# A change to a kernel

A Trainium2 kernel in Tile. Each change is traced through the code before it is run; then its result is given, and at the end why.

## The inputs

From the reference program:

~~~python
D_MODEL = 2048
BATCH = 1
SEQ = 256
DEPTH = 1
FOX_HEAD_DIM = 128
FOX_WIDTH = D_MODEL // 2
FOX_HEADS = FOX_WIDTH // FOX_HEAD_DIM
RWKV_HEAD_DIM = 64
RWKV_WIDTH = D_MODEL // 2
RWKV_HEADS = RWKV_WIDTH // RWKV_HEAD_DIM
DECAY_LORA = max(32, int(round(D_MODEL ** 0.5 * 1.8 / 32)) * 32)
AAA_LORA = max(32, int(round(D_MODEL ** 0.5 * 1.8 / 32)) * 32)
Q_BLOCK = 128
RMS_EPS = 1e-6
GN_EPS = 64e-5
L2_EPS = 1e-12
FOX_SIZES = (FOX_WIDTH, FOX_WIDTH, FOX_WIDTH, FOX_WIDTH, FOX_HEADS)
RWKV_SIZES = (RWKV_WIDTH, RWKV_WIDTH, RWKV_WIDTH, RWKV_WIDTH, DECAY_LORA, AAA_LORA)
FOX_COLS = sum(FOX_SIZES)
RWKV_COLS = sum(RWKV_SIZES)
IN_COLS = FOX_COLS + RWKV_COLS + 2 * D_MODEL
CHUNK = 64
EPS = 1e-6
CONV_WIDTH = 1024
CONV_K = 3
MLA_HEADS = 16
Q_LORA = 512
KV_LORA = 512
QK_NOPE = 128
QK_ROPE = 64
V_HEAD = 128
MLA_WIDTH = MLA_HEADS * V_HEAD
ROPE_THETA = 10000.0
MEM_TOKENS = 256
MEM_HEADS = 4
MEM_HEAD_DIM = 256
MEM_WIDTH = MEM_HEADS * MEM_HEAD_DIM
def setup_inputs(seed=0):
    out = dict(first_inputs(seed))
    for name, value in second_inputs(seed + 1).items():
        if name != "x":
            out[name + "_2"] = value
    return out
def setup_inputs(seed=0):
    import zlib
    import numpy as np
    out = dict(_drawn_inputs(seed))
    spreads = {}
    factors = {'rwkv_w2': 8.0,
     'rwkv_a0': 5.337,
     'rwkv_k_k': 4.762,
     'rwkv_k_a': 3.73,
     'rwkv_r_k': 4.365,
     'rwkv_ln_w': 4.186,
     'rwkv_ln_b': 8.0,
     'norm_g_2': 4.478,
     'mla_q_norm_g_2': 40.998,
     'mla_kv_norm_g_2': 50.559,
     'mla_qn_nope_g_2': 40.382,
     'mla_qn_rope_g_2': 58.968,
     'mla_kn_nope_g_2': 48.071,
     'mla_kn_rope_g_2': 61.665,
     'mem_norm_g_2': 36.639,
     'mem_qn_g_2': 42.091,
     'mem_kn_g_2': 46.526}
    for name, (base, spread) in spreads.items():
        noise = np.random.default_rng([zlib.crc32(name.encode()), seed]).standard_normal(out[name].shape)
        drawn = base * np.exp(spread * noise) if base else spread * noise
        out[name] = __import__('jax').numpy.asarray(drawn.astype(out[name].dtype))
    for name, factor in factors.items():
        out[name] = (out[name] * factor).astype(out[name].dtype)
    return out
~~~

## The kernel

This version passes the check below. Parts that the changes do not touch are left out, as marked.

~~~python
import math
from contextlib import ExitStack
import numpy as np
import concourse.bass as bass
import concourse.tile as tile
from concourse import mybir
from concourse._compat import with_exitstack
F32 = mybir.dt.float32
F32R = mybir.dt.float32r
I32 = mybir.dt.int32
AF = mybir.ActivationFunctionType
ALU = mybir.AluOpType
AX = mybir.AxisListType
PSUM = bass.MemoryType.PSUM
DRAM = bass.MemoryType.DRAM
NEG = -1.0e30
def _tiles(start, n):
    return [[(start + 128 * i, 128)] for i in range(n)]
def weight_groups():
    g = []
    def add(name, src, k, tiles, tm=False):
        g.append({"name": name, "src": src, "kt": k // 128, "tiles": tiles, "tm": tm})
# ... lines 23 to 50 left out
    def conv(b):
        for i, nm in enumerate(("cg", "cu", "cb", "cz")):
            add(f"{nm}{b}", w, 2048, _tiles((0, 2048, 1024, 3072)[i] + 512 * b, 4), tm=True)
    def heads(h):
        if h % 2 == 0:
            add(f"qr{h // 2}", "w_uq_2", 512,
                [[(192 * (8 * (h // 2) + 2 * i + e) + 128, 64) for e in range(2)] for i in range(4)])
        add(f"qn{h}", "w_uq_2", 512, [[(192 * (4 * h + i), 128)] for i in range(4)])
        add(f"kn{h}", "w_ukv_2", 512, [[(256 * (4 * h + i), 128)] for i in range(4)])
        add(f"kv{h}", "w_ukv_2", 512, [[(256 * (4 * h + i) + 128, 128)] for i in range(4)], tm=True)
    def gated(gate, start, proj, src, k, j):
        add(f"{gate}{j}", w, 2048, _tiles(start + 512 * j, 4), tm=True)
        add(f"{proj}{j}", src, k, _tiles(512 * j, 4), tm=True)
# ... lines 64 to 101 left out
        for i, t in enumerate(e["tiles"]):
# ... lines 103 to 109 left out
PARAMS = [
# ... lines 111 to 115 left out
PCOL = {}
# ... lines 117 to 120 left out
NPAR = _o
def pack_params(inp):
    def flat(n):
        return np.asarray(inp[n]).reshape(-1)
    mix = flat("rwkv_shift_mix")
    zeros = np.zeros(128, np.float32)
    def padded(v):
        return np.concatenate([v, zeros[:128 - len(v)]])
    fb = np.zeros(128, np.float32)
    fb[96:104] = flat("fox_forget_bias")
    v = {
# ... lines 132 to 137 left out
        "qr_g": np.tile(flat("mla_qn_rope_g_2"), 2), "kn_g": flat("mla_kn_nope_g_2"),
        "kr_g": np.tile(flat("mla_kn_rope_g_2"), 2), "mem_g": flat("mem_norm_g_2"),
# ... lines 140 to 145 left out
CONSTS = [("ident", 128), ("invf", 1), ("sgn", 1), ("rmask", 128), ("cmask", 256)]
CCOL = {}
# ... lines 148 to 151 left out
NCON = _o
NCON2 = CCOL["rmask"][0]
def make_consts():
# ... lines 155 to 162 left out
    v = {
        "ident": np.eye(128), "rmask": rmask * 1.0, "cmask": np.concatenate([np.zeros((128, 128)), causal], 1),
        "invf": np.tile(inv, 4)[:, None], "sgn": np.where(s < 32, -1.0, 1.0)[:, None]
# ... lines 166 to 170 left out
SELS = [("e64", 224), ("e128", 224), ("blk", 128), ("cen", 128), ("row", 8)]
SCOL = {}
# ... lines 173 to 176 left out
NSEL = _o
def make_selectors():
    p = np.arange(128)
    x = np.arange(224) - 96
    e64 = x[None, :] // 16 == p[:, None] // 64
    e128 = np.tile(x // 32 == 0, (128, 1))
    blk = (p[:, None] // 64) == (p[None, :] // 64)
    row = (p[:, None] % 32 == np.arange(8)[None, :]) & (p[:, None] < 64)
    return np.concatenate([e64, e128, blk, np.eye(128) - blk / 64.0, row], 1).astype(np.float32)
@with_exitstack
def hybrid_kernel(ctx: ExitStack, tc: tile.TileContext, io, out):
    nc = tc.nc
    TE, ACT, DVE, POOL = nc.tensor, nc.scalar, nc.vector, nc.gpsimd
    clock = {"pe": 0.0, "dve": 0.0, "act": 0.0}
    def fsz(ap):
        n = 1
        for s in ap.shape[1:]:
            n *= s
        return n
    def tt(o, a, b, op):
        clock["dve"] += CD + fsz(o) / 960.0
        DVE.tensor_tensor(out=o, in0=a, in1=b, op=op)
    def mul(o, a, b):
        tt(o, a, b, ALU.mult)
    def add(o, a, b):
        tt(o, a, b, ALU.add)
    def sub(o, a, b):
        tt(o, a, b, ALU.subtract)
    def ts(o, a, s1, op0, s2=None, op1=None):
        clock["dve"] += CD + fsz(o) / 1920.0
        if op1 is None:
            DVE.tensor_scalar(out=o, in0=a, scalar1=s1, scalar2=None, op0=op0)
        else:
            DVE.tensor_scalar(out=o, in0=a, scalar1=s1, scalar2=s2, op0=op0, op1=op1)
    def stt(o, a, s, b, op0, op1):
        clock["dve"] += CD + fsz(o) / 960.0
        DVE.scalar_tensor_tensor(out=o, in0=a, scalar=s, in1=b, op0=op0, op1=op1)
    def vcopy(o, a):
        clock["dve"] += CD + fsz(o) / 1920.0
        DVE.tensor_copy(o, a)
    def red(o, a, op):
        clock["dve"] += CD + fsz(a) / 960.0
        DVE.tensor_reduce(out=o, in_=a, axis=AX.X, op=op)
    def act(o, a, f, scale=1.0, bias=None, accum=None):
        clock["act"] += CA + fsz(o) / 1200.0
        kw = {}
        if bias is not None:
            kw["bias"] = bias
        if accum is not None:
            kw["accum_out"] = accum
        ACT.activation(out=o, in_=a, func=f, scale=scale, **kw)
    def acopy(o, a, scale=1.0):
        act(o, a, AF.Copy, scale=scale)
    def mm(o, l, r, start=True, stop=True):
        n = fsz(o)
        clock["pe"] += max(PEF + n / 2400.0, 0.109) if l.dtype == F32R else max(n / 600.0, fsz(l) / 1200.0)
        TE.matmul(o, lhsT=l, rhs=r, start=start, stop=stop)
    cpool = ctx.enter_context(tc.tile_pool(name="const", bufs=1))
    wpool = ctx.enter_context(tc.tile_pool(name="wts", bufs=4))
    apool = ctx.enter_context(tc.tile_pool(name="acts", bufs=NA4))
    spool = ctx.enter_context(tc.tile_pool(name="small", bufs=NB1))
    gpool = ctx.enter_context(tc.tile_pool(name="gps", bufs=5, space=PSUM))
    ppool = ctx.enter_context(tc.tile_pool(name="sps", bufs=3, space=PSUM))
    dpool = ctx.enter_context(tc.tile_pool(name="scr", bufs=1, space=DRAM))
    serial = [0]
    def nm(s):
        serial[0] += 1
        return f"{s}_{serial[0]}"
    def a4(name, dt=F32):
        return apool.tile([128, 4, 256], dt, name=nm(name), tag="a4")
    def b1(name, dt=F32, shape=(128, 256)):
        return spool.tile(list(shape), dt, name=nm(name), tag="b1")
    def b2(name, dt=F32):
        return spool.tile([128, 512], dt, name=nm(name), tag="b2", bufs=NB2)
    def tiny(name, n):
        return spool.tile([128, n], F32, name=nm(name), tag="tiny", bufs=8)
    def bank(name):
        return ppool.tile([128, 512], F32, name=nm(name), tag="s")
    par = cpool.tile([128, NPAR], F32, name="par")
    con = cpool.tile([128, NCON2], F32, name="con")
    con1 = cpool.tile([128, NCON - NCON2], F32, name="con1", tag="early_late2")
    xt = [a4("xt") for _ in range(4)]
    nc.scalar.dma_start(out=par, in_=io["params"])
    def pc(n, i=0, k=1, p0=0, p1=128):
        o = PCOL[n][0]
        return par[p0:p1, o + i:o + i + k]
    def cc(n, p0=0, p1=128, c0=0, c1=None):
        o, w = CCOL[n]
        t, o = (con, o) if o < NCON2 else (con1, o - NCON2)
        return t[p0:p1, o + c0:o + (w if c1 is None else c1)]
    def sel(n, c0, c1, p1=128):
        return conr[0:p1, SCOL[n] + c0:SCOL[n] + c1]
    conr = cpool.tile([128, NSEL], F32R, name="conr")
    ones_r = conr[:, SCOL["e128"] + 96:SCOL["e128"] + 97].to_broadcast([128, 128])
    one1 = cpool.tile([128, 1], F32, name="one1")
    DVE.memset(one1, 1.0)
    ones = one1.to_broadcast([128, 128])
    ssq = bank("ssq")[:, :256]
    for _ in range(NWARM):
        TE.matmul(ssq, lhsT=ones, rhs=one1.to_broadcast([128, 256]), start=True, stop=True)
    omm = cpool.tile([128, 34], F32, name="omm")
    hw0 = cpool.tile([128, 8], F32, name="hw0")
    ha0 = cpool.tile([128, 8], F32, name="ha0")
    ka2 = cpool.tile([128, 8], F32, name="ka2")
    oka = cpool.tile([128, 8], F32, name="oka")
    qns = cpool.tile([128, 2], F32, name="qns")
    mqs = cpool.tile([128, 2], F32, name="mqs")
    def derive_params():
        mu0 = PCOL["mu_r"][0]
        ts(omm, par[:, mu0:mu0 + 34], -1.0, ALU.mult, 1.0, ALU.add)
        ts(hw0, pc("w0", 0, 8), 0.5, ALU.mult)
        ts(ha0, pc("a0", 0, 8), 0.5, ALU.mult)
        ts(ka2, pc("k_a", 0, 8), 0.5, ALU.mult)
        ts(oka, pc("k_a", 0, 8), -0.5, ALU.mult, 1.0, ALU.add)
        ts(qns, par[:, PCOL["qn_g"][0]:PCOL["qn_g"][0] + 2], 192.0 ** -0.5, ALU.mult)
        ts(mqs, pc("mqn_g", 0, 2), 256.0 ** -0.5, ALU.mult)
    MU = {"r": ("mu_r", 0), "kr": ("mu_kr", 8), "vr": ("mu_vr", 16), "zb": ("mu_zb", 24), "wd": ("mu_wd", 32), "ad": ("mu_ad", 33)}
    groups, nblk = weight_groups()
    byname = {e["name"]: e for e in groups}
    st = {"dma": 0, "conv": 0}
    raw_t, hi_t, lo_t = {}, {}, {}
    def block_at(i):
        if i >= 12:
            return i
        return 4 + 2 * (i // 3) + i % 3 - 1 if i % 3 else i // 3
    def half(p):
        return slice(512 * p, 512 * p + 512)
    def dma_to(n):
        while st["dma"] < min(n, nblk):
            i = st["dma"]
            j = block_at(i)
            raw_t[j] = wpool.tile([128, 1024], F32, name=nm("raw"), tag="raw", bufs=NRAW)
            x = i // 3
            if i == 0:
                for p in range(2):
                    nc.scalar.dma_start(out=xt[0][:, 2 * p:2 * p + 2, :], in_=io["xT"][:, 2 * p:2 * p + 2, :])
                    nc.sync.dma_start(out=raw_t[j][:, half(p)], in_=io["W"][j, :, half(p)])
            else:
                if i % 3 == 0 and x < 4:
                    nc.sync.dma_start(out=xt[x], in_=io["xT"][:, 4 * x:4 * x + 4, :])
                if i == 12:
                    nc.sync.dma_start(out=lw2f[0:96, :], in_=io["w2"])
                    nc.sync.dma_start(out=la2f[0:96, :], in_=io["a2"])
                nc.sync.dma_start(out=raw_t[j], in_=io["W"][j])
            st["dma"] += 1
    def conv_to(n):
        while st["conv"] < min(n, nblk):
            i = st["conv"]
            j = block_at(i)
            dma_to(i + 1)
            hi_t[j] = wpool.tile([128, 1024], F32R, name=nm("whi"), tag="hi", bufs=NHI)
            lo_t[j] = wpool.tile([128, 1024], F32R, name=nm("wlo"), tag="lo", bufs=NHI)
            for p in ([half(0), half(1)] if i == 0 else [slice(0, 1024)]):
                acopy(hi_t[j][:, p], raw_t[j][:, p])
                sub(lo_t[j][:, p], raw_t[j][:, p], hi_t[j][:, p].bitcast(F32))
            del raw_t[j]
            st["conv"] += 1
            dma_to(i + 1 + NRAW)
    pace = {'m': MARGIN[0], 's': SLACK[0]}
    jobs = []
    class Job:
        def __init__(self, gen):
            self.gen, self.done, self.soft, self.ready = gen, False, False, 0.0
        def step(self):
            before = dict(clock)
            try:
                self.soft = next(self.gen) == SOFT
            except StopIteration:
                self.done = True
            for e in ("dve", "act"):
                if clock[e] > before[e]:
                    self.ready = max(self.ready, clock[e] + HOP)
        def waits(self):
            return self.done or (not self.soft and clock["pe"] < self.ready)
    forced = [False]
    def lag(n=LAG):
        t = clock["pe"] + n
        while clock["pe"] < t and not forced[0]:
            yield
    def spawn(gen):
        j = Job(gen)
        jobs.append(j)
        return j
    def finish(*js):
        forced[0] = True
        while any(not j.done for j in js):
            for j in js:
                if not j.done:
                    j.step()
        forced[0] = False
        jobs[:] = [j for j in jobs if not j.done]
    def busy():
        return max(clock["dve"], clock["act"]) > clock["pe"] + pace['m']
    def pump():
        for e in ("dve", "act"):
            clock[e] = max(clock[e], clock["pe"] - pace['s'])
        for j in list(jobs[:MAXJOBS]):
            for _ in range(NSTEP):
                if busy() or j.waits():
                    break
                j.step()
                if not j.soft:
                    break
        jobs[:] = [j for j in jobs if not j.done]
    def gemm(name, pairs, evac):
        e = byname[name]
        cols, per, kt, base, nt = e["cols"], e["per"], e["kt"], e["off"], len(e["tiles"])
        step = 1
        acc = None
        for b0 in range(0, e["nb"], step):
            bl = list(range(base + b0, base + min(b0 + step, e["nb"])))
            conv_to(bl[-1] + 1)
            conv_to(bl[-1] + 1 + AHEAD)
            ks = [(b, i, (b - base) * per + i) for b in bl for i in range(per)]
            if acc is None:
                acc = [gpool.tile([128, 512], F32, name=nm(f"acc.{name}"), tag="g") for _ in range(2 if e["tm"] else nt)]
            for q in sorted({k // 4 for _, _, k in ks}):
                if (q, id(pairs[q][0])) in making:
                    finish(making.pop((q, id(pairs[q][0]))))
            if e["tm"]:
                for t in range(2):
                    for b, i, k in ks:
                        wh = hi_t[b][:, i * cols:(i + 1) * cols]
                        wl = lo_t[b][:, i * cols:(i + 1) * cols]
                        ah = pairs[k // 4][0][:, k % 4, 128 * t:128 * t + 128]
                        al = pairs[k // 4][1][:, k % 4, 128 * t:128 * t + 128]
                        mm(acc[t], ah, wh, start=k == 0, stop=False)
                        mm(acc[t], ah, wl, start=False, stop=False)
                        mm(acc[t], al, wh, start=False, stop=k == kt - 1)
                        if i == per - 1:
                            pump()
                    if ks[-1][2] == kt - 1:
                        evac(t, acc[t])
            else:
                for c in range(nt):
                    o = acc[c][:, :256]
                    for b, i, k in ks:
                        s = i * cols + 128 * c
                        wh, wl = hi_t[b][:, s:s + 128], lo_t[b][:, s:s + 128]
                        ah, al = pairs[k // 4][0][:, k % 4, :], pairs[k // 4][1][:, k % 4, :]
                        mm(o, wh, ah, start=k == 0, stop=False)
                        mm(o, wh, al, start=False, stop=False)
                        mm(o, wl, ah, start=False, stop=k == kt - 1)
                    if ks[-1][2] == kt - 1:
                        evac(c, o)
                    pump()
            for b in bl:
                del hi_t[b], lo_t[b]
    making = {}
    def tm4(t):
        return t.rearrange("p a b -> p (a b)").rearrange("p (t c) -> p t c", t=2)
    def to_pair(x, pair, gain=None):
        for i in range(2):
            ps = bank("tr").rearrange("p (c t) -> p c t", c=2)
            for c in range(2):
                for t in range(2):
                    o = 256 * i + 128 * c
                    TE.transpose(ps[:, c, 128 * t:128 * t + 128], in_=x[:, t, o:o + 128], identity=cc("ident"))
                    clock["pe"] += 0.11
            yield
            if gain is None:
                split(ps, pair[0][:, 2 * i:2 * i + 2, :], pair[1][:, 2 * i:2 * i + 2, :])
            else:
                for c in range(2):
                    k = 2 * i + c
                    acopy(pair[0][:, k, :], ps[:, c, :], scale=gain(k))
                    stt(pair[1][:, k, :], ps[:, c, :], gain(k), pair[0][:, k, :].bitcast(F32), ALU.mult, ALU.subtract)
            yield
    def make_pair(q, x, pair):
        making[q, id(pair[0])] = spawn(to_pair(x, pair))
    def split(src, hi, lo):
        acopy(hi, src)
        sub(lo, src, hi.bitcast(F32))
    def mm2(o, l, hi, lo, start=True, stop=True):
        mm(o, l, hi, start=start, stop=False)
        mm(o, l, lo, start=False, stop=stop)
    def new_pair(name):
        return a4(name + "h", F32R), a4(name + "l", F32R)
    def claim(t):
        DVE.memset(t[:, 0, 0:1].bitcast(F32) if t.dtype != F32 else t[:, 0, 0:1], 0.0)
        return t
    def out4(name, dt=F32):
        return claim(a4(name, dt))
    def out_pair(name):
        return tuple(claim(t) for t in new_pair(name))
    def rsqrt(x, y, t, g):
        ts(t.bitcast(I32), x.bitcast(I32), 1, ALU.logical_shift_right)
        ts(y.bitcast(I32), t.bitcast(I32), -1.0, ALU.mult, float(0x5F3759DF), ALU.add)
        yield SOFT
        mul(t, y, y)
        mul(t, t, x)
        yield SOFT
        ts(g, t, 0.375, ALU.mult, -1.25, ALU.add)
        mul(g, g, t)
        yield SOFT
        stt(y, g, 1.875, y, ALU.add, ALU.mult)
        mul(t, y, y)
        yield SOFT
        mul(t, t, x)
        ts(t, t, -0.5, ALU.mult, 1.5, ALU.add)
        yield SOFT
        mul(y, y, t)
    def run(gen):
        for _ in gen:
            pass
    def rs512(x, n=512):
        y, t, g = b2("rsy"), b2("rst"), b2("rsg")
        yield from rsqrt(x, y[:, :n], t[:, :n], g[:, :n])
        rs512.out = y[:, :n]
    def head_rs(sq, which, scale, eps, op=ALU.add):
        ps = bank("hs")[:, :256]
        hi, lo = a4("sqh", F32R), a4("sql", F32R)
        split(sq, hi, lo)
        yield
        for c in range(4):
            pick = sel(("e64", "e128")[which], 96 - 32 * c, 224 - 32 * c)
            mm2(ps, pick, hi[:, c, :], lo[:, c, :], c == 0, c == 3)
        yield
        del hi, lo
        ms, y, t, g = b1("hms"), b1("hy"), b1("ht"), b1("hg")
        ts(ms, ps, scale, ALU.mult, eps, op)
        yield from rsqrt(ms, y, t, g)
        d = dpool.tile([8, 256], F32, name=nm("hd"), tag="hd", bufs=4)
        out = a4("hr")
        if which:
            POOL.dma_start(out=d[0:4, :], in_=y[0:128:32, :])
            POOL.dma_start(out=out, in_=d[0:4, :].unsqueeze(0).to_broadcast([128, 4, 256]))
        else:
            POOL.dma_start(out=d, in_=y[0:128:16, :])
            for e in range(2):
                POOL.dma_start(out=out[64 * e:64 * e + 64, :, :], in_=d[e:8:2, :].unsqueeze(0).to_broadcast([64, 4, 256]))
        head_rs.out = out
        yield from lag(2 * LAG)
    lw2 = a4("lw2")
    la2 = a4("la2")
    lw2f = lw2.rearrange("p a b -> p (a b)")
    la2f = la2.rearrange("p a b -> p (a b)")
    dma_to(NRAW)
    def fold(sq, r, i):
        add(sq[:, 0:2, :], sq[:, 0:2, :], sq[:, 2:4, :])
        if i:
            add(r, r, sq[:, 0, :])
            add(r, r, sq[:, 1, :])
        else:
            add(r, sq[:, 0, :], sq[:, 1, :])
    def sumsq_start(tiles):
        ps = bank("ssq")
        r = b1("sqr")
        for i, x in enumerate(tiles):
            sq = a4("sq")
            act(sq, x, AF.Square)
            fold(sq, r, i)
            yield
        mm(ps[:, :256], ones, r)
        sumsq_start.out = ps[:, :256]
    def mean_rsqrt(ps, n, eps):
        ms = b1("ms")
        ts(ms, ps, 1.0 / n, ALU.mult, eps, ALU.add)
        y = b1("rsn")
        t, g = b1("t"), b1("g")
        yield from rsqrt(ms, y, t, g)
        mean_rsqrt.out = y
    def norm_pairs(tiles, gain, rs, name, pairs):
        for i, x in enumerate(tiles):
            f = a4("nf")
            for c in range(4):
                stt(f[:, c, :], x[:, c, :], gain(4 * i + c), rs, ALU.mult, ALU.mult)
            p = new_pair(name)
            split(f, p[0], p[1])
            pairs.append(p)
            yield
    xg = []
    r0 = b1("sqr")
    def start_tile(i):
        x = xt[i]
        p = new_pair("xg")
        xg.append(p)
        for cs in ((range(2), range(2, 4)) if i == 0 else (range(4),)):
            for c in cs:
                acopy(p[0][:, c, :], x[:, c, :], scale=pc("norm_gain", 4 * i + c))
            for c in cs:
                stt(p[1][:, c, :], x[:, c, :], pc("norm_gain", 4 * i + c), p[0].bitcast(F32)[:, c, :], ALU.mult,
                    ALU.subtract)
            if cs[0] == 0:
                conv_to(3 * i + 1)
    def start_squares(i):
        sq = a4("sq")
        act(sq, xt[i], AF.Square)
        fold(sq, r0, i)
    def shifted(dst, ps, key, c, p1=128):
        name, o = MU[key]
        acopy(dst, ps, scale=omm[0:p1, o + c:o + c + 1])
        stt(dst[:, 1:256], ps[:, 0:255], pc(name, c, 1, 0, p1), dst[:, 1:256], ALU.mult, ALU.add)
    lora = {}
    h = []
    rkv = {}
    def evac_shift(key, b):
        t = out4(key)
        rkv[key, b] = t
        def f(c, ps):
            shifted(t[:, c, :], ps, key, 4 * b + c)
        return f
    def evac_scaled(key, b):
        t, xs = out4(key), out4("xs")
        rkv[key, b] = t
        def f(c, ps):
            mul(xs[:, c, :], ps, rs)
            shifted(t[:, c, :], xs[:, c, :], key, 4 * b + c)
        return f
    acc_l = [bank("lora")[:, :256] for _ in range(2)]
    acc_r = [gpool.tile([128, 512], F32, name=nm("acc.r0"), tag="g")[:, :256] for _ in range(4)]
    for b in range(4):
# ... lines 589 to 599 left out
        for acc, cols, blocks in ((acc_l, 256, [b]), (acc_r, 512, [4 + 2 * b, 5 + 2 * b])):
            per = 1024 // cols
            for c, o in enumerate(acc):
# ... lines 603 to 610 left out
                if b == 3:
                    if cols == 256:
# ... lines 613 to 615 left out
                        shifted(lora[key], lr[:, c, :], key, 0)
                    else:
                        evac(c, o)
            for j in blocks:
                del hi_t[j], lo_t[j]
    del ssq, r0
    def start_job():
        yield from norm_pairs(xt, lambda c: pc("norm_gain", c), rs, "h", h)
        xt.clear()
    j0 = spawn(start_job())
    TH = [a4("TH") for _ in range(2)]
    TA = [a4("TA") for _ in range(2)]
    cneg = cpool.tile([128, 256], F32R, name="cneg", tag="early_late")
    ctm = cpool.tile([128, 16], F32, name="ctm")
# ... lines 630 to 681 left out
    YB = [None, None]
    def rwkv_job(b):
# ... lines 684 to 688 left out
        LW = a4("LW")
# ... lines 690 to 694 left out
        LC = a4("LC")
# ... lines 696 to 707 left out
        KK, SQ = a4("KK"), a4("SQ")
# ... lines 709 to 716 left out
        AR = [a4("AR").rearrange("p a b -> p (a b)").rearrange("p (u k s) -> p u k s", u=8, k=2) for _ in range(2)]
        BK = [a4("BK").rearrange("p a b -> p (a b)").rearrange("p (u k s) -> p u k s", u=8, k=2) for _ in range(2)]
# ... lines 719 to 725 left out
        AV = a4("AV")
# ... lines 727 to 751 left out
        BV = a4("BV")
# ... lines 753 to 762 left out
        BT = [a4("BT").rearrange("p a b -> p (a b)").rearrange("p (u k) -> p u k", u=8) for _ in range(2)]
        SV = [a4("SV").rearrange("p a b -> p (a b)").rearrange("p (u k s) -> p u k s", u=8, k=2) for _ in range(2)]
# ... lines 765 to 786 left out
        GG = []
        Ld = dpool.tile([2, 2, 16, 32, 32], F32, name=nm("Ld"), tag="Ld", bufs=2)
# ... lines 789 to 808 left out
        LB = flat(W1)[0:64, :].rearrange("p (s t) -> p s t", s=32)
        XB = flat(W2)[0:64, :].rearrange("p (t c) -> p t c", t=32)
        XT = flat(W2)[64:128, :].rearrange("p (c t) -> p c t", c=32)
# ... lines 812 to 814 left out
        YF = a4("YF").rearrange("p a b -> p (a b)").rearrange("p (u t) -> p u t", u=16)
        POOL.memset(YF, 0.0)
        yield from lag()
        for j in range(31):
            n, w = 31 - j, j + 1
            TM = b1("TM")[0:64, 0:n * w].rearrange("p (i c) -> p i c", i=n)
# ... lines 821 to 825 left out
        Xd = dpool.tile([2, 2, 16, 32, 32], F32, name=nm("Xd"), tag="Xd", bufs=2)
        Yd = dpool.tile([2, 2, 16, 32, 32], F32, name=nm("Yd"), tag="Yd", bufs=2)
        POOL.dma_start(out=Xd.rearrange("a b u s t -> (a b u) (s t)"), in_=flat(W2)[0:64, :])
        POOL.dma_start(out=Yd.rearrange("a b u s t -> (a b u) (s t)"), in_=flat(W2)[64:128, :])
        XA = b2("XA").rearrange("p (u c) -> p u c", u=16)
# ... lines 831 to 847 left out
        UA = b2("UA").rearrange("p (u c) -> p u c", u=16)
# ... lines 849 to 866 left out
        ZL = a4("ZL").rearrange("p a b -> p (a b)").rearrange("p (u v) -> p u v", u=16)
# ... lines 868 to 877 left out
        S = None
        for c in range(4):
            u_of = lambda j: 4 * j + c
            Z = ZL[:, c:16:4, :]
# ... lines 882 to 900 left out
            for i in range(2):
                for hh in range(2):
                    o = SV[i][hs[hh], c:8:4, hh, :]
                    if hh:
                        vcopy(o, sa[hs[hh], 2 * i:2 * i + 2, :])
                    else:
                        acopy(o, sa[hs[hh], 2 * i:2 * i + 2, :])
            yield
# ... lines 909 to 921 left out
            if c < 3:
                S = b1("S").rearrange("p (j v) -> p j v", j=4)
                pcb = pch.rearrange("p (j c) -> p j c", c=4)[:, :, c:c + 1].to_broadcast([128, 4, 64])
                if S_old is None:
                    mul(S, sp, pcb)
                else:
                    add(S, sp, S_old)
                    mul(S, S, pcb)
# ... lines 930 to 933 left out
        CE, SQ = a4("CE"), a4("SQ")
# ... lines 935 to 957 left out
    def evac_q(b):
        t = out4("fq")
        fq[b] = t
        return lambda c, ps: acopy(t[:, c, :], ps, scale=128.0 ** -0.5)
    def evac_copy(d, b, name):
        t = out4(name)
        d[b] = t
        return lambda c, ps: acopy(t[:, c, :], ps)
    def evac_tm(d, b, name):
        def f(t, ps):
            if t not in d:
                d[t] = a4(name).rearrange("p a b -> p (a b)")
            acopy(d[t][:, 512 * b:512 * b + 512], ps)
        return f
    def silu2(dst, ps):
        t = b1("th")
        act(t, ps, AF.Tanh, scale=0.5)
        stt(dst, t, 1.0, ps, ALU.add, ALU.mult)
    def evac_silu(d, b, name):
        t = out4(name)
        d[b] = t
        return lambda c, ps: silu2(t[:, c, :], ps)
# ... lines 980 to 993 left out
    def fox_job(b):
# ... lines 995 to 997 left out
        for i in range(4):
# ... lines 999 to 1020 left out
            PT = b2("PT")
# ... lines 1022 to 1036 left out
    def rwkv_second():
        finish_inline = jr0
        while not finish_inline.done:
            yield
        yield from rwkv_job(1)
    jr1 = spawn(rwkv_second())
    jf = []
    def evac_v(b):
        t4 = out4("fv").rearrange("p a b -> p (a b)")
        fv[b] = t4
        return lambda t, ps: acopy(t4[:, 512 * t:512 * t + 512], ps)
# ... lines 1048 to 1054 left out
    def evac_zb(b):
        t = out4("szb")
        szb[b] = t
        def f(c, ps):
            d = b1("zb")
            shifted(d, ps, "zb", 4 * b + c)
            silu2(t[:, c, :], d)
        return f
# ... lines 1063 to 1065 left out
    def gate(d):
        g = tm4(out4("gate"))
        d["g"] = g
        return lambda t, ps: act(g[:, t, :], ps, AF.Tanh, scale=0.5)
    gt = {}
    MF = []
# ... lines 1072 to 1100 left out
        def evac_pr(t, ps, mf=MF[j], g=gb[j]):
            x = b2("pr")
            stt(x, g[:, t, :], 1.0, ps, ALU.add, ALU.mult)
            add(mf[:, t, :], mf[:, t, :], x)
# ... lines 1105 to 1111 left out
    def mem_job():
        mt = []
        for i in range(4):
            t = a4("mt")
            POOL.dma_start(out=t, in_=io["memT"][:, 4 * i:4 * i + 4, :])
            mt.append(t)
        yield
        yield
        yield from sumsq_start(mt)
        yield from mean_rsqrt(sumsq_start.out, 2048.0, 1e-6)
        yield from norm_pairs(mt, lambda c: pc("mem_g", c), mean_rsqrt.out, "memn", memn)
# ... lines 1123 to 1128 left out
    def x1_sums(j, x):
        g = tm4(a4("x1g"))
        XG.append(g)
        for t in range(2):
            mul(g[:, t, :], x[:, t, :], fg[j // 2][:, j % 2, :])
            act(b2("sq1"), x[:, t, :], AF.Square, accum=sums[:, 0, t, j:j + 1])
            yield
            act(b2("sq2"), g[:, t, :], AF.Square, accum=sums[:, 1, t, j:j + 1])
        yield
# ... lines 1138 to 1142 left out
        def evac_x1(t, ps, x=x):
            stt(x[:, t, :], ps, 0.5, x[:, t, :], ALU.mult, ALU.add)
# ... lines 1145 to 1148 left out
    xbd = [dpool.tile([128, 2, 512], F32, name=nm("xbd")) for _ in range(4)]
# ... lines 1150 to 1199 left out
    cos, sin = cpool.tile([128, 256], F32, name="cos"), cpool.tile([128, 256], F32, name="sin")
# ... lines 1201 to 1246 left out
    KRh = cpool.tile([128, 256], F32R, name="KRh", tag="early_late")
    KRl2 = cpool.tile([128, 2, 256], F32R, name="KRl", tag="early_late2")
# ... lines 1249 to 1319 left out
        def evac_cb(t, ps):
            finish(jc)
            mul(g[:, t, :], g[:, t, :], ps)
# ... lines 1323 to 1325 left out
        def evac_cz(t, ps):
            x = b2("cz")
            act(x, ps, AF.Tanh, scale=0.5)
            stt(x, x, 1.0, ps, ALU.add, ALU.mult)
            stt(g[:, t, :], x, 0.5, g[:, t, :], ALU.mult, ALU.mult)
        gemm(f"cz{b}", h2, evac_cz)
        make_pair(b, g, p)
    lo = {}
    qr, qn, kn, kv = {}, {}, {}, {}
    def nope_norm(t, gain):
        sq = a4("nsq")
        act(sq, t, AF.Square)
        yield
        yield from head_rs(sq, 1, 1.0 / 128.0, 1e-6)
        stt(t, t, gain, head_rs.out, ALU.mult, ALU.mult)
        yield
    def mla_job(g):
        qt, kt_, o = qn[g], kn[g], a4("mo")
        lo[g] = o
        yield from nope_norm(qt, qns[:, 0:1])
        yield from nope_norm(kt_, pc("kn_g"))
        for i in range(4):
            hd = 4 * g + i
            q, k = qt[:, i, :], kt_[:, i, :]
            qro = qr[hd // 8][hd % 2][:, (hd % 8) // 2, :]
            ps = bank("ls")
            outs = [ps[:, 0:128], ps[:, 128:384]]
            for t, w in enumerate(outs):
                mm(w, q[:, 128 * t:128 * t + 128], k[:, 0:128 + 128 * t], start=t == 0, stop=False)
            for t, w in enumerate(outs):
                for x in (KRh, KRl[hd % 2]):
                    mm(w, qro[:, 128 * t:128 * t + 128], x[:, 0:128 + 128 * t], start=False, stop=t == 1 and x is not KRh)
            yield
            DVE.memset(ps[0:64, 64:128], NEG)
            DVE.memset(ps[0:64, 320:384], NEG)
            clock["dve"] += 0.5
            sm = b2("sm")
            parts = [sm[:, 0:128], sm[:, 128:384]]
            yield from softmax_rows([ps[:, 0:128], ps[:, 128:384]], parts, None)
            pt = bank("lpt")
            for j in range(3):
                TE.transpose(pt[:, 128 * j:128 * j + 128], in_=sm[:, 128 * j:128 * j + 128], identity=cc("ident"))
                clock["pe"] += 0.11
            yield
            PT = b2("PT")
            acopy(PT[:, 0:384], pt[:, 0:384])
            yield
            po = bank("lpo")
            v0, v1 = kv[g][:, 128 * i:128 * i + 128], kv[g][:, 512 + 128 * i:640 + 128 * i]
            mm(po[:, 0:128], v0, PT[:, 0:128])
            mm(po[:, 128:256], v0, PT[:, 128:256], start=True, stop=False)
            mm(po[:, 128:256], v1, PT[:, 256:384], start=False, stop=True)
            yield
            acopy(o[:, i, :], po[:, 0:256])
        del qn[g], kn[g], kv[g]
    jq = {}
    def q_rope_all(g):
        t = qr.pop(g)
        sq = a4("rsq")
        act(sq, t, AF.Square)
        yield
        yield from head_rs(sq, 0, 1.0 / 64.0, 1e-6)
        stt(t, t, qns[:, 1:2], head_rs.out, ALU.mult, ALU.mult)
        yield
        yield from rotate(t, 4, t)
        yield
        qr[g] = []
        for e in range(2):
            p, o = slice(64 * e, 64 * e + 64), slice(64 - 64 * e, 128 - 64 * e)
            x = a4("qro", F32R)
            acopy(x[p, :, :], t[p, :, :])
            sub(x[o, :, :], t[p, :, :], x[p, :, :].bitcast(F32))
            qr[g].append(x)
            yield
    def mla_seq(g, after):
        while any(not j.done for j in after):
            yield
        yield from mla_job(g)
    prev = []
    def head_groups(g):
        if g % 2 == 0:
            gemm(f"qr{g // 2}", lat["cq"], evac_copy(qr, g // 2, "qr"))
            jq[g // 2] = spawn(q_rope_all(g // 2))
        gemm(f"qn{g}", lat["cq"], evac_copy(qn, g, "qn"))
        gemm(f"kn{g}", lat["ckv"], evac_copy(kn, g, "kn"))
        t4 = out4("kv").rearrange("p a b -> p (a b)")
        kv[g] = t4
        gemm(f"kv{g}", lat["ckv"], lambda t, ps: acopy(t4[:, 512 * t:512 * t + 512], ps))
        prev.append(spawn(mla_seq(g, [jq[g // 2]] + prev[-1:])))
    mq, szm, om = {}, {}, []
    def mem_attn():
        yield from mem_norm(mq, lambda c: mqs[:, c:c + 1])
        for b in range(2):
            p = new_pair("om")
            for e in range(2):
                hd = 2 * b + e
                ps = bank("ms")
                for t in range(2):
                    for c in range(2):
                        mm(ps[:, 256 * t:256 * t + 256], mq[b][:, 2 * e + c, 128 * t:128 * t + 128], mk[b][:, 2 * e + c, :],
                           start=c == 0, stop=c == 1)
                    yield
                sm = b2("msm")
                parts = [sm[:, 0:256], sm[:, 256:512]]
                yield from softmax_rows([ps[:, 0:256], ps[:, 256:512]], parts, None)
                pt = bank("mpt")
                for mt in range(2):
                    for t in range(2):
                        o = 256 * mt + 128 * t
                        TE.transpose(pt[:, o:o + 128], in_=sm[:, 256 * t + 128 * mt:256 * t + 128 * mt + 128],
                                     identity=cc("ident"))
                        clock["pe"] += 0.11
                yield
                PT = b2("mPT")
                acopy(PT, pt)
                yield
                po = bank("mpo")
                for c in range(2):
                    for mt in range(2):
                        mm(po[:, 256 * c:256 * c + 256], mv[mt][:, 256 * hd + 128 * c:256 * hd + 128 * c + 128],
                           PT[:, 256 * mt:256 * mt + 256], start=mt == 0, stop=mt == 1)
                    yield
                of = b2("mof").rearrange("p (a b) -> p a b", a=2)
                cs = slice(2 * e, 2 * e + 2)
                stt(of, po.rearrange("p (a b) -> p a b", a=2), 0.5, szm[b][:, cs, :], ALU.mult, ALU.mult)
                split(of, p[0][:, cs, :], p[1][:, cs, :])
                yield
            om.append(p)
    MG = []
    def evac_gated(j):
        if j == len(MG):
            m0 = tm4(out4("mg"))
            MG.append(m0)
            return lambda t, ps: stt(m0[:, t, :], gt["g"][:, t, :], 1.0, ps, ALU.add, ALU.mult)
        mg = MG[j]
        def f(t, ps):
            x = b2("ga")
            stt(x, gt["g"][:, t, :], 1.0, ps, ALU.add, ALU.mult)
            add(mg[:, t, :], mg[:, t, :], x)
        return f
    for b in range(2):
        gemm(f"mq{b}", h2, evac_copy(mq, b, "mq"))
    for b in range(2):
        gemm(f"mz{b}", h2, evac_silu(szm, b, "szm"))
    finish(*jl2)
    finish(*jk)
    ja = spawn(mem_attn())
    head_groups(0)
    conv_groups(0)
    head_groups(1)
    conv_groups(1)
    finish(ja)
    mq.clear(), mk.clear(), mv.clear(), szm.clear()
    for j in range(4):
        gemm(f"gm{j}", h2, gate(gt))
        gemm(f"mo{j}", om, evac_gated(j))
        if j == 0:
            head_groups(2)
    om.clear()
    for j in range(4):
        gemm(f"gc{j}", h2, gate(gt))
        gemm(f"co{j}", oc, evac_gated(j))
        if j == 0:
            head_groups(3)
            lat.clear()
    oc.clear()
    finish(*prev)
    ol = []
    for j in range(4):
        p = out_pair("ol")
        ol.append(p)
        def evac_lz(c, ps, p=p, j=j):
            t = b1("lz")
            silu2(t, ps)
            stt(t, t, 0.5, lo[j][:, c, :], ALU.mult, ALU.mult)
            split(t, p[0][:, c, :], p[1][:, c, :])
        gemm(f"lz{j}", h2, evac_lz)
    lo.clear()
    mg = []
    for j in range(4):
        gemm(f"gl{j}", h2, gate(gt))
        p = out_pair("mg")
        mg.append(p)
        gemm(f"lo{j}", ol, evac_gated(j))
        make_pair(j, MG[j], p)
    MG.clear()
    ol.clear()
    h2.clear()
    def evac_out(j):
        x = tm4(a4("xo"))
        nc.gpsimd.dma_start(out=x, in_=xbd[j])
        def f(t, ps):
            stt(x[:, t, :], ps, 0.5, x[:, t, :], ALU.mult, ALU.add)
            nc.sync.dma_start(out=out[128 * t:128 * t + 128, 512 * j:512 * j + 512], in_=x[:, t, :])
        return f
    for j in range(4):
        gemm(f"w2{j}", mg, evac_out(j))
NWARM = 5
MAGIC = 12582912.0
TWO_PI = (6.28125, 0.0019350051879882812, 3.0199159819567e-07)
NA4, NB1, NB2 = 33, 7, 5
NRAW, NHI, AHEAD = 4, 4, 3
MARGIN, SLACK = (1.5, 0), (1.5, 1)
MAXJOBS, NSTEP = 3, 6
CD, CA, PEF = 0.15, 0.17, 0.0133
LAG, HOP = 5, 0.0
SOFT = 1
def kernel(**inputs):
    import concourse.bacc as bacc
    from concourse.bass_utils import run_bass_kernel_spmd
    a = {k: np.asarray(v) for k, v in inputs.items()}
    def channel_major(v):
        return np.ascontiguousarray(v.reshape(256, 16, 128).transpose(2, 1, 0))
    arrays = {
        "xT": channel_major(a["x"]),
        "xtm": np.ascontiguousarray(a["x"].reshape(2, 128, 4, 512).transpose(1, 2, 0, 3)),
        "fng": np.ascontiguousarray(np.broadcast_to(a["final_norm_gain"].reshape(1, 2048), (128, 2048))),
        "cwt": np.ascontiguousarray(np.broadcast_to(
            a["conv_w_2"].reshape(3, 2, 512).transpose(1, 0, 2)[None], (128, 2, 3, 512))),
        "memT": channel_major(a["mem_2"]),
        "pos": np.ascontiguousarray(np.broadcast_to(a["positions_2"].reshape(1, 256), (128, 256))),
        "params": pack_params(a),
        "consts": make_consts(),
        "selectors": make_selectors(),
        "w2": np.ascontiguousarray(a["rwkv_w2"].reshape(96, 1024)),
        "a2": np.ascontiguousarray(a["rwkv_a2"].reshape(96, 1024)),
        "W": pack_weights(a),
    }
    nc = bacc.Bacc("TRN2", target_bir_lowering=False, num_devices=1)
    io = {n: nc.dram_tensor(f"in_{n}", v.shape, mybir.dt.from_np(v.dtype), kind="ExternalInput").ap()
          for n, v in arrays.items()}
    out = nc.dram_tensor("out_tm", (256, 2048), F32, kind="ExternalOutput").ap()
    with tile.TileContext(nc, schedule_with_timeline_sim=True) as tc:
        hybrid_kernel(tc, io, out)
    r = run_bass_kernel_spmd(nc, [{f"in_{n}": v for n, v in arrays.items()}], core_ids=[0])
    return np.asarray(r.results[0]["out_tm"]).reshape(1, 256, 2048)
~~~

## The check

Each version is built for the chip and then run in the instruction-level simulator with its race detector on. The run must end, and the outputs must be finite and agree with the reference within bounds. A version can fail by a data race, a semaphore race, a deadlock, NaN or inf, wrong values, a read of memory that it has not written, or a refusal by the build. The simulator fills memory that was never written with NaN and refuses most reads of bytes that still belong to an earlier tile. Tile gives a tile its slot at its first write; tiles of one tag take their slots in the order in which the code first writes them, while other ready work may be reordered; a deadlock over slots is found when the kernel is built.

## Change 1, to the kernel above

~~~diff
--- before.py
+++ after.py
@@ -1523,8 +1523,8 @@
 NWARM = 5
 MAGIC = 12582912.0
 TWO_PI = (6.28125, 0.0019350051879882812, 3.0199159819567e-07)
-NA4, NB1, NB2 = 33, 7, 5
-NRAW, NHI, AHEAD = 4, 4, 3
+NA4, NB1, NB2 = 31, 7, 5
+NRAW, NHI, AHEAD = 4, 5, 4
 MARGIN, SLACK = (1.5, 0), (1.5, 1)
 MAXJOBS, NSTEP = 3, 6
 CD, CA, PEF = 0.15, 0.17, 0.0133
~~~

### Trace

1. Hunk by hunk. `NA4` 33 → 31: pool `acts`, tag `a4`, `[128,4,256]` tiles of 4096 bytes per partition. `NHI` 4 → 5: tags `hi` and `lo` in `wts`, 4096 bytes each. `AHEAD` 3 → 4: only the second `conv_to` in `gemm`. `NRAW`, PSUM pools and semaphores are untouched.

2. Space. `acts` loses 2 × 4096 = 8192 bytes per partition. `hi` and `lo` gain one slot each, 8192 bytes. The net is zero, so the allocation total does not grow and this cannot cause an out-of-space refusal.

3. Can the deeper lookahead exhaust `hi`/`lo`? In `gemm` at block n, `conv_to(n + 1 + AHEAD)` converts through block n+4. Blocks n..n+4 are five tiles against `NHI` = 5. On the next trip, n+5 takes the slot of n, whose matmuls are already written; `del hi_t[b], lo_t[b]` follows them. Closed. At the end, `min(n, nblk)` caps it.

4. Can raw tiles block? `conv_to` calls `dma_to(i + 1)`, converts i, then calls `dma_to(i + 1 + NRAW)`: blocks i+1..i+4 occupy four slots, with block i's readers already written. Unchanged by the hunk. Closed.

5. Do 31 `a4` slots suffice? A slot is returned only after its tile's last access. If first writes in code order need a 32nd tile while 31 still have accesses later in the code, no slot can come free. The stretch to count is after `head_groups(2)`, called at `j == 0` of the `gm`/`mo` loop.

6. Long-lived tiles there:
 - `h2` feeds k = 2048 gemms through `pairs[k // 4]`: 4 pairs, 8 tiles, read until `gl3`.
 - `om`: `om.append(p)` for two b, 4 tiles, read until `mo3`.
 - `oc`: k = 1024, 2 pairs, 4 tiles, read by `co0`..`co3`.
 - `lat["cq"]`, `lat["ckv"]`: k = 512, one pair each, 4 tiles, read again by `head_groups(3)`.
 - `MG[0]`: 1, read in `lo0` and by the `make_pair` after it.

 Sum: 21. The creation lines of `h2`, `oc` and `lat` are partly left out; the printed indexing `[:, k % 4, ...]` fits the `new_pair` shape.

7. Head tiles. `mla_seq(2, [jq[1]] + prev[-1:])` starts only after job 1 is done, so `lo[0]` and `lo[1]` are written, and `evac_lz` reads them much later: +2, 23. `qn[2]`, `kn[2]`, `kv[2]` are live: +3, 26. `jq[1]` has finished, so `qr[1]` holds two `qro` tiles: +2, 28.

8. Is a gate tile live too? `spawn(mla_seq(...))` is the last line of `head_groups(2)`, and the next statement is `gemm(f"gm{j}", h2, gate(gt))` with j = 1. Its argument runs `out4("gate")`, whose `claim` memsets the tile before `gemm` can pump any job. It is read in `mo1`. +1, 29.

9. `nope_norm` then does `sq = a4("nsq")`, written by Square: 30. `head_rs` allocates `hi, lo`; `split` writes `hi`: 31, then `sub(lo, src, ...)` first-writes `lo` while `sq` and `hi` are still needed: 32. The old limit of 33 held this; 31 does not.

10. Could the job run late enough to miss this overlap? Only if it waited past `mo3`, when `om` ends. `pump()` is called through every block of `gm1`, `mo1`, `gm2`, and so on; by the `mm` clock formula a `gm` gemm of 96 matmuls of 512 columns is about 22 units, against lags of 2 × `LAG` = 10 in the rope job. Starting after `mo3` is implausible. Even in `mo1`, `MG[1]` makes it one more.

11. Could reordering free a slot? The blocked `lo` needs a release. `sq` is held by that very `sub`; `hi` by the later `mm2`. The gate needs `mo1`'s evacuation, which writes `MG[1]`, a later `a4` first write. `om` needs `mo3`, behind further gates. `lat` needs `head_groups(3)`. `qn`, `kn`, `kv` and `qro` need the same blocked job. The circle closes.

12. Other stretches, such as `mem_attn` beside `conv_groups`, or `rwkv_job`, may be tight as well, but their deciding lines are partly left out. The final `gl`/`lo` stretch holds at most 8 + 8 + 8 + 4 + 1 = 29 and fits.

13. Weighing: weight buffering and space close. The `a4` shortage of 32 against 31 follows from printed lines, given the pairs inferred in step 6. The forecast is a slot deadlock, found as the kernel is built, before any simulated value.

Verdict before the run: it deadlocks (chance of passing: 8 in 100).

### Result

The version deadlocked.

~~~text
DeadlockException: Deadlock detected!
Tile sql_2361_14360 (needed by I-14362, InstTensorTensor from kernel.py::198) is waiting for a slot of tag 'a4' of pool 'acts' (bufs=31); all of that tag's slots are held by ckvh_1654_10368, ckvl_1655_10369, cqh_1614_10078, cql_1615_10079, h2h_1422_8745, h2h_1433_8816, h2h_1441_8881, h2h_1449_8940, h2l_1423_8746, h2l_1434_8817, h2l_1442_8882, h2l_1450_8941, kn_2296_14036, kv_2309_14114, mg_2248_13779, mg_2348_14321, mo_1894_11934, mo_2088_12941, nsq_2355_14344, och_1974_12327, och_2168_13351, ocl_1975_12328, ocl_2169_13352, omh_1842_11675, omh_1900_11965, oml_1843_11676, oml_1901_11966, qn_227 [cut]
Tile acc.gm3_2431_14708 (needed by I-14715, InstMatmult from kernel.py::233) is waiting for a slot of tag 'g' of pool 'gps' (bufs=5); all of that tag's slots are held by acc.gm2_2376_14436, acc.gm2_2377_14437, acc.gm3_2430_14707, acc.mo2_2413_14620, acc.mo2_2414_14621.
Tile whi_2432_14721 (needed by I-14723, InstActivation from kernel.py::227) is waiting for a slot of tag 'hi' of pool 'wts' (bufs=5); all of that tag's slots are held by whi_2410_14614, whi_2415_14638, whi_2420_14661, whi_2423_14679, whi_2427_14701.
Tile raw_2434_14725 (needed by I-14726, InstDMACopy from kernel.py::320) is waiting for a slot of tag 'raw' of pool 'wts' (bufs=4); all of that tag's slots are held by raw_2417_14642, raw_2422_14665, raw_2425_14683, raw_2429_14705.
If the tiles on a line above must be live at the same time, raise bufs= for their tag or give some of them another tag.
  line 1558, in kernel: with tile.TileContext(nc, schedule_with_timeline_sim=True) as tc:
~~~

## Trying a fix

Step 9 found it: `sql_2361_14360`, written by InstTensorTensor, is the 32nd `a4` tile against bufs=31; the list is cut after `qn_227`. `gate` is absent where the sorted list would show it; `mg_2348` counts instead. Restore `NA4`; pay its 8192 bytes from `raw`, keeping DMA points.

~~~diff
--- before.py
+++ after.py
@@ -313,7 +313,7 @@
                     nc.sync.dma_start(out=raw_t[j][:, half(p)], in_=io["W"][j, :, half(p)])
             else:
-                if i % 3 == 0 and x < 4:
-                    nc.sync.dma_start(out=xt[x], in_=io["xT"][:, 4 * x:4 * x + 4, :])
-                if i == 12:
+                if i % 3 == 1 and x < 3:
+                    nc.sync.dma_start(out=xt[x + 1], in_=io["xT"][:, 4 * x + 4:4 * x + 8, :])
+                if i == 10:
                     nc.sync.dma_start(out=lw2f[0:96, :], in_=io["w2"])
                     nc.sync.dma_start(out=la2f[0:96, :], in_=io["a2"])
@@ -1524,6 +1524,6 @@
 MAGIC = 12582912.0
 TWO_PI = (6.28125, 0.0019350051879882812, 3.0199159819567e-07)
-NA4, NB1, NB2 = 31, 7, 5
-NRAW, NHI, AHEAD = 4, 5, 4
+NA4, NB1, NB2 = 33, 7, 5
+NRAW, NHI, AHEAD = 2, 5, 4
 MARGIN, SLACK = (1.5, 0), (1.5, 1)
 MAXJOBS, NSTEP = 3, 6
~~~

`a4` returns to 33, and `NHI` 5 with `AHEAD` 4 stays. Two fewer `raw` slots free 8192 bytes, so the total equals the original kernel's. Each raw slot still frees at its conversion. Loads of `xt` and `lw2` move two blocks earlier, matching the shorter prefetch, so their place in code order holds. The risk is that earlier conversions shift the job clocks and raise an `a4` peak past 33; that seems unlikely. Chance of passing: 82 in 100.

The patched version passed the check.

The build and the run pass, though not on a chip. The patch cures the fault: `a4` has its 33 slots again, and `NHI` 5 with `AHEAD` 4 stays. It gives up the lower `NA4` and half of the `raw` prefetch, 4 blocks down to 2. The earlier `xt` and `lw2` loads were run only together with the smaller `NRAW`, so the run proves neither alone. Nor does it show that 32 slots would be too few.

## Why change 1 failed

The rule, from the statement of Tile under the check, is that the tiles of one tag take their slots in code order of first write. A tile written later in the code cannot step past a refused one to let a holder's last reader run. `om` therefore stays held: `mo3` lies behind gate claims that come after `lo` in that order. Before the change, 33 slots left room for the residual.

On a chip. The build stops while the instructions are being ordered, so no program exists and nothing reaches a chip.

The trace in hindsight. Step 9 decided it, and its total of 32 stands. Step 11 is false where it says of the gate: "writes `MG[1]`, a later `a4` first write". `out4("mg")` claims that tile before the `mo1` gemm, ahead of `nsq` and `lo`, so the `mo1` gate can be read and released. Steps 8 and 9 count that gate in the place that `MG[1]` takes. With both, demand is 33 in code order and falls to 32 once the gate is read.

Step 5 is too strong for the same reason: an access later in the code holds a slot only if it cannot run without the blocked tile or a tile of that tag first written after it.

Step 6 inferred the `h2`, `oc` and `lat` pairs partly from left-out lines; the named holders settle it. Step 10 guessed when the job runs; the serial numbers place it before `mo3`. The doubts of step 12 did not stop this build first, and the patched version, with 33 slots, met no such jam.

To carry over. When a change lowers `bufs` of a shared tag or adds live tiles to it, list the tiles live at each busy first write in code order, the tile being written included. Drop only those whose remaining accesses can run without that tile and without any tile of the tag first written after it, and compare that count with `bufs`.
